# A change to a kernel

A Trainium2 kernel in Tile. Each change is traced through the code before it is run; then its result is given, and at the end why.

## The inputs

From the reference program:

~~~python
D_MODEL = 1024
BATCH = 1
SEQ = 1024
DEPTH = 2
A_HEAD_DIM = 64
A_Q_HEADS = 8
A_KV_HEADS = 2
WINDOW = 128
ROPE_THETA = 10000.0
B_HEADS = 4
B_HEAD_DIM = 128
B_CONV = 4
B_CHUNK = 64
LRU_WIDTH = D_MODEL
LRU_BLOCKS = 4
LRU_CONV = 4
LRU_C = 8.0
D_FF = 4 * D_MODEL
A_Q_W = A_Q_HEADS * A_HEAD_DIM
A_KV_W = A_KV_HEADS * A_HEAD_DIM
B_W = B_HEADS * B_HEAD_DIM
HYB_SPLITS = (A_Q_W, A_KV_W, A_KV_W, 3 * B_W, B_W, B_HEADS, B_HEADS)
HYB_PROJ = A_Q_W + 2 * A_KV_W + 4 * B_W + 2 * B_HEADS
MIX_W = A_Q_W + B_W
N_HYB = (DEPTH + 1) // 2
N_REC = DEPTH // 2
DN_ALPHA = (2 * DEPTH) ** 0.25
DN_BETA = (8 * DEPTH) ** -0.25
LN_EPS = 1e-5
NORM_EPS = 1e-6
kernel_name = 'hybrid_swa_deltanet_rglru_deepnorm_trunk'
~~~

The reference program's inputs, by name, type and shape:

~~~text
x: float32 [1, 1024, 1024]
hyb_w_in: float32 [1, 1024, 2824]
hyb_sinks: float32 [1, 8]
hyb_conv_w: float32 [1, 4, 1536]
hyb_a_log: float32 [1, 4]
hyb_dt_bias: float32 [1, 4]
hyb_norm_w: float32 [1, 128]
hyb_w_out: float32 [1, 1024, 1024]
rec_w_in: float32 [1, 1024, 2048]
rec_conv_w: float32 [1, 4, 1024]
rec_conv_b: float32 [1, 1024]
rec_w_a: float32 [1, 4, 256, 256]
rec_b_a: float32 [1, 1024]
rec_w_x: float32 [1, 4, 256, 256]
rec_b_x: float32 [1, 1024]
rec_lambda: float32 [1, 1024]
rec_w_out: float32 [1, 1024, 1024]
ln1_g: float32 [2, 1024]
ln1_b: float32 [2, 1024]
mlp_w1: float32 [2, 1024, 4096]
mlp_w2: float32 [2, 4096, 1024]
ln2_g: float32 [2, 1024]
ln2_b: float32 [2, 1024]
~~~

## The kernel

This version passes the check below. Parts that the changes do not touch are left out, as marked.

~~~python
from contextlib import ExitStack
import numpy as np
import concourse.bass as bass
from concourse import mybir
from concourse._compat import with_exitstack
F32 = mybir.dt.float32
F32R = mybir.dt.float32r
I32 = mybir.dt.int32
AF = mybir.ActivationFunctionType
ALU = mybir.AluOpType
AX = mybir.AxisListType
PSUM = bass.MemoryType.PSUM
P = 128
D = 1024
T = 1024
CH = 512
# ... lines 17 to 35 stand in the diff
    V, G, S, PE = nc.vector, nc.gpsimd, nc.scalar, nc.tensor
    cpool = ctx.enter_context(tc.tile_pool(name="cpool", bufs=1))
    gpool = ctx.enter_context(tc.tile_pool(name="gpool", bufs=14))
    wpool = ctx.enter_context(tc.tile_pool(name="wpool", bufs=2))
    tpool = ctx.enter_context(tc.tile_pool(name="tpool", bufs=14))
    pmm = ctx.enter_context(tc.tile_pool(name="pmm", bufs=4, space=PSUM))
    pmx = ctx.enter_context(tc.tile_pool(name="pmx", bufs=4, space=PSUM))
    dpool = ctx.enter_context(tc.tile_pool(name="dpool", bufs=1, space=bass.MemoryType.DRAM))
    uid = [0]
    def nm(s):
        uid[0] += 1
        return f"{s}_{uid[0]}"
    def gran(dt=F32):
# ... lines 49 to 54 stand in the diff
        return pmm.tile([P, 512], F32, tag="mm", name=nm("mm"))
    def mx_ps():
        return pmx.tile([P, 512], F32, tag="mx", name=nm("mx"))
    def v4(a):
        return a.rearrange("p (a b) -> p a b", a=4)
    def bc_last(a, n):
# ... lines 61 to 78 stand in the diff
    nsink, nexpa, rcs, rcn, hba, hbx = (kc[:, a:a + n] for a, n in
                                         ((0, 8), (8, 4), (12, 8), (20, 8), (28, 8), (36, 8)))
    V.tensor_scalar(nsink, W["sinks"], -1.0, None, ALU.mult)
    S.activation(nexpa, W["alog"], AF.Exp)
    V.tensor_scalar(nexpa, nexpa, -1.0, None, ALU.mult)
    V.tensor_scalar(hba, W["rba"], 0.5, None, ALU.mult)
    V.tensor_scalar(hbx, W["rbx"], 0.5, None, ALU.mult)
    scp = {}
    def softplus(o, x, n):
        t = cpool.tile([P, 6, 16], F32, name=nm("spt"), tag="spt")[:, :, :n]
        ab, e, d, z, z2, p = (t[:, i, :] for i in range(6))
        V.scalar_tensor_tensor(ab, x, -1.0, x, ALU.mult, ALU.max)
        S.activation(e, ab, AF.Exp, scale=-1.0)
        V.tensor_scalar(d, e, 2.0, None, ALU.add)
# ... lines 93 to 96 left out
        for k in (15, 13, 11, 9, 7, 5, 3):
            V.scalar_tensor_tensor(p, p, 1.0 / k, z2, ALU.add, ALU.mult)
# ... lines 99 to 101 left out
    def rsqrt(w, x, t, scale=1.0):
        V.tensor_scalar(w.bitcast(I32), x.bitcast(I32), -0.5, RSQRT_MAGIC, ALU.mult, ALU.add)
        c = 1.0
        for _ in range(3):
# ... lines 106 to 110 left out
            V.scalar_tensor_tensor(w, t, 3.0 * c * c, w, ALU.subtract, ALU.mult)
            c = -2.0 * c * c * c
        V.tensor_scalar(w, w, scale / c, None, ALU.mult)
    nlam = kc[:, 44:52]
    V.tensor_scalar(nlam, W["lam"], -1.0, None, ALU.mult)
    softplus(rcs, nlam, 8)
    V.tensor_scalar(rcn, rcs, 4.0, None, ALU.mult)
    V.tensor_scalar(rcs, rcs, -4.0, None, ALU.mult)
    wcount = [0]
    def wblock(src, n=1024):
        st = wpool.tile([P, 1024], F32, tag="ws", name=nm("ws"), bufs=3)[:, :n]
        nc.sync.dma_start(st, src)
# ... lines 123 to 128 stand in the diff
            S.copy(h, st)
        if wcount[0] % 4 == 0:
            G.tensor_tensor(l, st, h, ALU.subtract)
# ... lines 132 to 160 stand in the diff
                              I["xT"][:, 2 * k2:2 * k2 + 2, c * CH:(c + 1) * CH])
            for j in range(2):
# ... lines 163 to 178 stand in the diff
                for t in range(NT):
# ... lines 180 to 186 stand in the diff
        nc.scalar.dma_start(t[:, :1024], I["ln"][2 * which:2 * which + 1, :].to_broadcast([P, 1024]))
        nc.scalar.dma_start(t[:, 1024:], I["ln"][2 * which + 1:2 * which + 2, :].to_broadcast([P, 1024]))
        return t
    def layernorm(v, g, yT, n):
        st = cpool.tile([P, 24], F32, tag="lns", name=nm("lns"), bufs=4)
# ... lines 192 to 194 left out
        V.tensor_scalar(st[:, 14:15], st[:, 13:14], LN_EPS, None, ALU.add)
        rsqrt(st[:, 15:16], st[:, 14:15], st[:, 16:17])
        V.scalar_tensor_tensor(v, v, st[:, 12:13], g[:, :1024], ALU.subtract, ALU.mult)
        V.scalar_tensor_tensor(v, v, st[:, 15:16], g[:, 1024:], ALU.mult, ALU.add)
        if yT is not None:
            for q in range(2):
                ps = mx_ps()
                for k in range(4):
                    f = (4 * q + k) * P
                    PE.transpose(ps[:, k * P:(k + 1) * P], v[:, f:f + P], ident)
                h, l = yT.quad(q, n)
                split_ps(h, l, v4(ps))
    def ytile(yg, n):
        return yg[n // 2][:, (n % 2) * 1024:(n % 2 + 1) * 1024]
    def mlp(layer, c, yT, yg):
        w1, w2 = I[f"w1_{layer}"], I[f"w2_{layer}"]
        for e in range(8):
# ... lines 212 to 221 stand in the diff
                sh.append(h)
                sl.append(l)
                yield
            for half in range(2):
                ps = [mm_ps() for _ in range(NT)]
                for p in range(2):
                    wh, wl = wblock(w2[(e * 2 + half) * 2 + p])
                    for j in range(2):
                        f = 2 * p + j
                        for n in range(NT):
                            a, b = n * P, (n + 1) * P
                            mm3(ps[n], sh[f][:, a:b], sl[f][:, a:b], wh[:, j * 512:(j + 1) * 512],
                                wl[:, j * 512:(j + 1) * 512], f == 0, f == 3)
                    if p == 1:
                        for n in range(NT):
                            y = ytile(yg, n)[:, half * 512:(half + 1) * 512]
                            if e == 0:
# ... lines 239 to 276 stand in the diff
        xv = x.rearrange("p (h d) -> p h d", d=32)
        av = a.rearrange("p (h d) -> p h d", d=32)
        bv = b.rearrange("p (h d) -> p h d", d=32)
        G.tensor_tensor(av, xv, cs, ALU.mult)
        V.tensor_tensor(bv, xv, sn, ALU.mult)
# ... lines 282 to 293 stand in the diff
        qT = a
# ... lines 295 to 305 stand in the diff
        mx, nmx, den, es = (sc[:, i * 8:(i + 1) * 8] for i in range(4))
        yield
        pm = []
        for gp in range(2):
            ps = [mx_ps().rearrange("p (g k) -> p g k", g=2) for _ in range(2)]
            for g2 in range(2):
                g = 2 * gp + g2
                for i, (kk, _) in enumerate(keys):
                    for h in range(2):
# ... lines 315 to 321 stand in the diff
                                           ALU.add, ALU.max, mx[:, i:i + 1])
                pm.append(pt)
        V.scalar_tensor_tensor(nmx, mx, -0.125, nsink, ALU.mult, ALU.min)
        V.tensor_tensor(es, W["sinks"], nmx, ALU.add)
        S.activation(es, es, AF.Exp)
        yield
        for m in range(4):
            for g2 in range(2):
                i = 2 * (2 * (m // 2) + g2) + m % 2
                S.activation(pm[m][:, g2, :w], pm[m][:, g2, :w], AF.Exp, bias=nmx[:, i:i + 1], scale=0.125,
                             accum_out=den[:, i:i + 1])
# ... lines 333 to 366 stand in the diff
    def delta_scalars(c, st):
        t = cpool.tile([P, 5, 4, NT], F32, tag="dsc", name=nm("dsc"), bufs=2)
        bl = st["ba"][:, :, 0:4].rearrange("p n h -> p h n")
        al = st["ba"][:, :, 4:8].rearrange("p n h -> p h n")
        beta, g, eG, et, el = (t[:, i] for i in range(5))
        S.activation(beta, bl, AF.Tanh, scale=0.5)
        V.tensor_scalar(beta, beta, 0.5, 0.5, ALU.mult, ALU.add)
        V.tensor_tensor(g, al, bc_last(W["dt"], NT), ALU.add)
        gf = g.rearrange("p h n -> p (h n)")
        softplus(gf, gf, 16)
        V.tensor_tensor(g, g, bc_last(nexpa, NT), ALU.mult)
        ps = mx_ps()
        for i, m in enumerate((U, M1, ones)):
            PE.matmul(ps[:, i * 16:(i + 1) * 16], m, gf, start=True, stop=True)
        S.activation(t[:, 2:5].rearrange("p a h n -> p (a h n)"), ps[:, :48], AF.Exp)
        st["beta"], st["g"], st["eG"], st["et"], st["el"] = beta, g, eG, et, el
# ... lines 383 to 390 stand in the diff
        else:
            G.tensor_scalar(y, raw[:, 0:512], wt(0), bias, ALU.mult, ALU.add)
        G.tensor_tensor(y, y, tmp, ALU.add)
        for j in range(2, 4):
            V.scalar_tensor_tensor(y, raw[:, j:j + 512], wt(j), y, ALU.mult, ALU.add)
    def head_front(c, h, x, d):
        for j, name in enumerate("kqv"):
            ps = proj_fm(I["hin_fm"][h * 4 + j], x)
            i = h * 3 + j
            raw = t2w()
            if c == 0:
                G.memset(raw[:, 0:3], 0.0)
            else:
                G.tensor_copy(raw[:, 0:3], halo[:, i, :])
# ... lines 405 to 413 stand in the diff
            yield
    def head_mid(c, h, st, d, oT, x):
        k, q, vv = d["k"], d["q"], d["v"]
        beta, g, eG, et, el, neG = (st[n][:, h, :] for n in ("beta", "g", "eG", "et", "el", "neG"))
# ... lines 418 to 493 stand in the diff
        for n in range(NT):
            a = slice(n * P, (n + 1) * P)
            pt = mx_ps()
            first = c == 0 and n == 0
            R = sv[:, a]
            if not first:
                PE.matmul(pt[:, 0:P], k[:, a], Sh, start=True, stop=True)
                PE.matmul(pt[:, P:2 * P], q[:, a], Sh, start=True, stop=True)
                V.scalar_tensor_tensor(R, pt[:, 0:P], neG[:, n:n + 1], R, ALU.mult, ALU.add)
                S.activation(O[:, a], pt[:, P:2 * P], AF.Copy, scale=eG[:, n:n + 1])
            PE.matmul(pt[:, 2 * P:3 * P], X[:, a], R, start=True, stop=True)
            S.activation(vt[:, a], pt[:, 2 * P:3 * P], AF.Copy, scale=bb[:, n:n + 1])
            PE.matmul(pt[:, 0:P], kt[:, a], vt[:, a], start=True, stop=True)
            PE.matmul(pt[:, 3 * P:], QK[:, a], vt[:, a], start=True, stop=True)
            if first:
                V.tensor_copy(Sh, pt[:, 0:P])
                V.tensor_copy(O[:, a], pt[:, 3 * P:])
            else:
                V.scalar_tensor_tensor(Sh, Sh, el[:, n:n + 1], pt[:, 0:P], ALU.mult, ALU.add)
# ... lines 513 to 519 stand in the diff
        for n in range(NT):
            a = slice(n * P, (n + 1) * P)
            S.activation(M[:, a], O[:, a], AF.Square, accum_out=sso[:, n:n + 1])
        rq = rho[:, 4:8]
        V.tensor_tensor(v2, sso, rq, ALU.mult)
        V.tensor_tensor(v2, v2, rq, ALU.mult)
        V.tensor_scalar(v2, v2, 1.0 / (128.0 * 128.0), EPS, ALU.mult, ALU.add)
        rsqrt(rs, v2, tmp[:, 0:4], scale=0.5 * 128.0 ** -0.5)
        V.tensor_tensor(rs, rs, rq, ALU.mult)
        G.tensor_tensor(v4(O), v4(O), bc_last(rs, P), ALU.mult)
        ps = mx_ps()
        for n in range(NT):
            a = slice(n * P, (n + 1) * P)
            PE.transpose(ps[:, a], O[:, a], ident)
        V.scalar_tensor_tensor(z, ps, W["nw"], z, ALU.mult, ALU.mult)
        S.copy(oT.h(4 + h), z)
        V.tensor_tensor(oT.l(4 + h), z, oT.h(4 + h), ALU.subtract)
        yield
    rhalo = cpool.tile([P, 8, 3], F32, name="rhalo")
    rlast = cpool.tile([P, 8], F32, name="rlast")
    def rec_block(c, b, x, hT):
        xc, xch, xcl = [], [], []
        for j in range(2):
            i = 2 * b + j
            ps = proj_fm(I["rin"][4 * b + j], x)
            raw = t2w()
            if c == 0:
                G.memset(raw[:, 0:3], 0.0)
            else:
                G.tensor_copy(raw[:, 0:3], rhalo[:, i, :])
            S.copy(raw[:, 3:515], ps)
            if c == 0:
# ... lines 552 to 560 stand in the diff
            xch.append(h)
            xcl.append(l)
            yield
        wh, wl = wblock(I["rg"][b])
        whv = wh.rearrange("p (g k c) -> p g k c", g=2, k=2)
        wlv = wl.rearrange("p (g k c) -> p g k c", g=2, k=2)
        for j in range(2):
            i = 2 * b + j
            gp = []
            for g in range(2):
# ... lines 571 to 574 left out
                gp.append(ps)
            r, a = t2(), t2()
            S.activation(r, gp[0], AF.Tanh, bias=hba[:, i:i + 1], scale=0.5)
            iv = t2()
            S.activation(iv, gp[1], AF.Tanh, bias=hbx[:, i:i + 1], scale=0.5)
            S.activation(a, r, AF.Exp, bias=rcs[:, i:i + 1], scale=rcs[:, i:i + 1])
# ... lines 581 to 593 left out
            ps = proj_fm(I["rin"][4 * b + 2 + j], x)
            g2 = t2()
            S.activation(g2, ps, AF.Square)
            V.scalar_tensor_tensor(g2, g2, 1.0 / GELU_C, ps, ALU.add, ALU.mult)
            S.activation(g2, g2, AF.Tanh, scale=GELU_C * GELU_S)
            V.scalar_tensor_tensor(g2, g2, 1.0, ps, ALU.add, ALU.mult)
            V.scalar_tensor_tensor(g2, g2, 0.5, hh, ALU.mult, ALU.mult)
            S.copy(hT.h(i), g2)
            V.tensor_tensor(hT.l(i), g2, hT.h(i), ALU.subtract)
            yield
    def run(gen):
        for _ in gen:
            pass
    def weave(main, side, n_main, n_side):
        done = 0
        for i, _ in enumerate(main):
            want = (i + 1) * n_side / n_main
            while side is not None and done < want:
                if next(side, "end") == "end":
                    side = None
# ... lines 614 to 653 stand in the diff
            y = ytile(yg, n)
            layernorm(y, g, yT, n)
# ... lines 656 to 687 stand in the diff
def _tm(w, width):
    k, n = w.shape
    return np.ascontiguousarray(
        w.reshape(k // 256, 2, P, n // width, width).transpose(3, 0, 2, 1, 4).reshape(-1, P, 2 * width))
def _layout(inputs):
    a = {k: np.asarray(v) for k, v in inputs.items()}
    r = {}
    x = a["x"][0]
    r["x"] = np.ascontiguousarray(x)
    r["xT"] = np.ascontiguousarray(x.T.reshape(KT, P, T).transpose(1, 0, 2))
    w = a["hyb_w_in"][0]
    qc = np.array([(kv * 4 + g) * 64 + d for g in range(4) for kv in range(2) for d in range(64)])
    r["hin_q"] = _tm(w[:, qc], 512)
    r["hin_kv"] = _tm(np.concatenate([w[:, 512:768], w[:, 2816:2824]], axis=1), 264)
    qkv = w[:, 768:2304]
    cols, taps = [], []
    for h in range(4):
        for off in (512, 0, 1024):
            cols.append(768 + off + h * P + np.arange(P))
# ... lines 707 to 726 left out
    def put(name, v):
        o, n = SM[name]
        sm[:, o:o + n] = v
# ... lines 730 to 735 left out
    for n, k in (("rcb", "rec_conv_b"), ("rba", "rec_b_a"), ("rbx", "rec_b_x"), ("lam", "rec_lambda")):
        put(n, a[k][0].reshape(8, P).T)
    r["small"] = sm
    r["consts"] = _consts()
    return r
def _consts():
    c = np.zeros((P, CM_W), np.float32)
    i = np.arange(P)
    def put(name, v):
        o, n = CM[name]
        c[:, o:o + n] = v
    put("ident", np.eye(P))
    put("U", i[:, None] <= i[None, :])
    put("M1", i[:, None] > i[None, :])
    q, k = i[:, None], i[None, :]
    put("amask", np.concatenate([np.where(k > q, 0.0, NEG), np.where(k <= q, 0.0, NEG)], axis=1))
    half = 32
    f = np.float32
    inv = f(10000.0) ** (-np.arange(half, dtype=f) / f(half))
# ... lines 755 to 763 stand in the diff
    import concourse.tile as _tile
    from concourse.bass_utils import run_bass_kernel_spmd as _run
    nc = _bacc.Bacc("TRN2", target_bir_lowering=False, num_devices=1)
    arrays = _layout(inputs)
    aps = {k: nc.dram_tensor(k, v.shape, mybir.dt.from_np(v.dtype), kind="ExternalInput").ap()
           for k, v in arrays.items()}
    out = nc.dram_tensor("out", (T, D), F32, kind="ExternalOutput").ap()
# ... lines 771 to 773 left out
    return r.results[0]["out"].reshape(1, T, D)
~~~

## The check

Each version is built for the chip and then run in the instruction-level simulator with its race detector on. The run must end, and the outputs must be finite and agree with the reference within bounds. A version can fail by a data race, a semaphore race, a deadlock, NaN or inf, wrong values, a read of memory that it has not written, or a refusal by the build. The simulator fills memory that was never written with NaN and refuses most reads of bytes that still belong to an earlier tile. Tile gives a tile its slot at its first write; tiles of one tag take their slots in the order in which the code first writes them, while other ready work may be reordered; a deadlock over slots is found when the kernel is built.

## Change 1, to the kernel above

~~~diff
--- before.py
+++ after.py
@@ -17,19 +17,22 @@
 NT = CH // P
 KT = D // P
 ALPHA = 4 ** 0.25
+LEAD = 40
+LAG = 3
 LN_EPS = 1e-5
 EPS = 1e-6
 NEG = -1.0e30
 RSQRT_MAGIC = 1597463007.0
 GELU_C = 0.044715
 GELU_S = 0.7978845608028654
-LEVELS = (1, 2, 4, 8, 16, 32, 64)
+LEVELS = (2, 4, 8, 16)
 SM = dict(sinks=(0, 8), alog=(8, 4), dt=(12, 4), nw=(16, 1), hcw=(17, 48), rcw=(65, 32), rcb=(97, 8),
           rba=(105, 8), rbx=(113, 8), lam=(121, 8))
 SM_W = 129
-CM = dict(ident=(0, 128), U=(128, 128), M1=(256, 128), amask=(384, 256), cos=(640, 256), sin=(896, 256))
-CM_LVL = 1152
-CM_W = CM_LVL + len(LEVELS) * 128
+CM = dict(ident=(0, 128), U=(128, 128), M1=(256, 128), amask=(384, 256), cos=(640, 256), sin=(896, 256),
+          blk=(1152, 128), nm1=(1280, 32), eye=(1312, 32))
+CM_LVL = 1344
+CM_W = CM_LVL + len(LEVELS) * 32
 @with_exitstack
 def trunk(ctx: ExitStack, tc, I, out):
     nc = tc.nc
@@ -49,6 +52,8 @@
         return gpool.tile([P, 2048], dt, tag="g", name=nm("g"))
     def t2(dt=F32):
         return tpool.tile([P, 516], dt, tag="t", name=nm("t"))[:, :512]
+    def s2t(dt=F32):
+        return tpool.tile([P, 516], dt, tag="s", name=nm("s"), bufs=10)[:, :512]
     def t2w():
         return tpool.tile([P, 516], F32, tag="t", name=nm("t"))
     def mm_ps():
@@ -61,18 +66,14 @@
         return a.unsqueeze(2).to_broadcast([P, a.shape[1], n])
     def bc_mid(a, n):
         return a.unsqueeze(1).to_broadcast([P, n, a.shape[1]])
-    csb = cpool.tile([P, CM_LVL], F32, name="csb")
-    nc.scalar.dma_start(csb, I["consts"][:, :CM_LVL])
-    lst = gran()[:, :CM_W - CM_LVL]
-    nc.scalar.dma_start(lst, I["consts"][:, CM_LVL:])
-    lsb = cpool.tile([P, CM_W - CM_LVL], mybir.dt.bfloat16, name="lsb")
-    V.tensor_copy(lsb, lst)
+    csb = cpool.tile([P, CM_W], F32, name="csb")
+    nc.scalar.dma_start(csb, I["consts"])
     sm = cpool.tile([P, SM_W], F32, name="sm")
     nc.scalar.dma_start(sm, I["small"])
     C = {k: csb[:, o:o + n] for k, (o, n) in CM.items()}
     W = {k: sm[:, o:o + n] for k, (o, n) in SM.items()}
     ident, U, M1 = C["ident"], C["U"], C["M1"]
-    lvl = {b: lsb[:, i * 128:(i + 1) * 128] for i, b in enumerate(LEVELS)}
+    lvl = {b: csb[:, CM_LVL + i * 32:CM_LVL + (i + 1) * 32] for i, b in enumerate(LEVELS)}
     ones = cpool.tile([P, P], F32, name="ones")
     G.memset(ones, 1.0)
     kc = cpool.tile([P, 64], F32, name="kc")
@@ -123,6 +124,7 @@
         h = wpool.tile([P, 1024], F32R, tag="wh", name=nm("wh"))[:, :n]
         l = wpool.tile([P, 1024], F32R, tag="wl", name=nm("wl"))[:, :n]
         wcount[0] += 1
+        unit()
         if wcount[0] % 3 == 0:
             V.tensor_copy(h, st)
         else:
@@ -132,29 +134,34 @@
         else:
             V.tensor_tensor(l, st, h, ALU.subtract)
         return h, l
+    NOSYNC = mybir.DependencyInfo(mybir.DependencyClass.NoSync, mybir.DependencyReason.SCHED_ONLY)
+    dense = dict(last=None, prev=None)
+    def unit():
+        dense["prev"] = dense["last"]
     def mm3(ps, lh, ll, rh, rl, start, stop):
-        PE.matmul(ps, lh, rh, start=start, stop=False)
+        first = PE.matmul(ps, lh, rh, start=start, stop=False)
+        if dense["prev"] is not None:
+            tc.add_manual_dep(first.ins, dense["prev"].ins.name, NOSYNC, reason="dense order")
         PE.matmul(ps, lh, rl, start=False, stop=False)
-        PE.matmul(ps, ll, rh, start=False, stop=stop)
+        dense["last"] = PE.matmul(ps, ll, rh, start=False, stop=stop)
     class ActT:
         def __init__(self):
-            self.hg = [gran(F32R) for _ in range(2)]
-            self.lg = [gran(F32R) for _ in range(2)]
-        def _v(self, g, k, a, b):
-            return g[k // 4].rearrange("p (k t) -> p k t", k=4)[:, k % 4, a:b]
+            self.g = {}
+        def _g(self, hl, q):
+            if (hl, q) not in self.g:
+                self.g[hl, q] = gran(F32R)
+            return self.g[hl, q].rearrange("p (k t) -> p k t", k=4)
         def h(self, k, a=0, b=CH):
-            return self._v(self.hg, k, a, b)
+            return self._g("h", k // 4)[:, k % 4, a:b]
         def l(self, k, a=0, b=CH):
-            return self._v(self.lg, k, a, b)
+            return self._g("l", k // 4)[:, k % 4, a:b]
         def quad(self, q, n):
             a, b = n * P, (n + 1) * P
-            return (self.hg[q].rearrange("p (k t) -> p k t", k=4)[:, :, a:b],
-                    self.lg[q].rearrange("p (k t) -> p k t", k=4)[:, :, a:b])
+            return self._g("h", q)[:, :, a:b], self._g("l", q)[:, :, a:b]
     def split_ps(h, l, ps):
         S.copy(h, ps)
         V.tensor_tensor(l, ps, h, ALU.subtract)
-    def load_xT(c):
-        x = ActT()
+    def load_xT(c, x):
         for k2 in range(KT // 2):
             st = wpool.tile([P, 1024], F32, tag="ws", name=nm("ws"), bufs=3)[:, :1024]
             nc.sync.dma_start(st.rearrange("p (k t) -> p k t", k=2),
@@ -163,16 +170,18 @@
                 k = 2 * k2 + j
                 S.copy(x.h(k), st[:, j * 512:(j + 1) * 512])
                 V.tensor_tensor(x.l(k), st[:, j * 512:(j + 1) * 512], x.h(k), ALU.subtract)
-        return x
+            yield
     def proj_fm(src, x):
         wh, wl = wblock(src)
         ps = mm_ps()
         for k in range(KT):
             mm3(ps, wh[:, k * P:(k + 1) * P], wl[:, k * P:(k + 1) * P], x.h(k), x.l(k), k == 0, k == KT - 1)
         return ps
-    def proj_tm(srcs, x, n, nk=KT):
+    def proj_tm(srcs, x, n, nk=KT, pre=None):
         ps = [mm_ps() for _ in range(NT)]
         for k2, src in enumerate(srcs):
+            if pre is not None:
+                next(pre, None)
             wh, wl = wblock(src, 2 * n)
             for j in range(2):
                 k = 2 * k2 + j
@@ -180,7 +189,7 @@
                     a, b = t * P, (t + 1) * P
                     mm3(ps[t][:, :n], x.h(k, a, b), x.l(k, a, b), wh[:, j * n:(j + 1) * n],
                         wl[:, j * n:(j + 1) * n], k == 0, k == nk - 1)
-            yield ps
+        return ps
     gb = {}
     def load_gb(which):
         t = gran()
@@ -212,10 +221,9 @@
             sh, sl = [], []
             for f in range(4):
                 ps = proj_fm(w1[e * 4 + f], yT)
-                r = tpool.tile([P, 512], F32, tag="r", name=nm("r"), bufs=2)
+                r = s2t()
                 S.activation(r, ps, AF.Relu)
-                h = tpool.tile([P, 512], F32R, tag="sh", name=nm("sh"), bufs=4)
-                l = tpool.tile([P, 512], F32R, tag="sl", name=nm("sl"), bufs=4)
+                h, l = s2t(F32R), s2t(F32R)
                 S.activation(h, r, AF.Square)
                 G.tensor_tensor(r, r, r, ALU.mult)
                 V.tensor_tensor(l, r, h, ALU.subtract)
@@ -239,38 +247,41 @@
                                 V.scalar_tensor_tensor(y, y, ALPHA, ps[n], ALU.mult, ALU.add)
                             else:
                                 V.tensor_tensor(y, y, ps[n], ALU.add)
-                    yield
-    def out_proj(w, oT, resid, g, yT):
+                yield
+    def out_proj(w, oT, resid, g, yT, res):
         yg = [gran() for _ in range(2)]
+        res["yg"] = yg
         for n in range(NT):
             nc.scalar.dma_start(ytile(yg, n), resid(n))
         for half in range(2):
-            for ps in proj_tm([w[half * 4 + i] for i in range(4)], oT, 512):
-                yield
+            ps = proj_tm([w[half * 4 + i] for i in range(4)], oT, 512)
             for n in range(NT):
                 y = ytile(yg, n)[:, half * 512:(half + 1) * 512]
                 V.scalar_tensor_tensor(y, y, ALPHA, ps[n], ALU.mult, ALU.add)
+            yield
         for n in range(NT):
             layernorm(ytile(yg, n), g, yT, n)
-        out_proj.yg = yg
+            yield
     att = dict(kT=None, v=None)
-    def attn_proj(c, x, st):
-        for ps in proj_tm([I["hin_q"][i] for i in range(4)], x, 512):
-            yield
-        st["q"] = []
-        for n in range(NT):
-            q = t2()
-            S.copy(q, ps[n])
-            st["q"].append(q)
-        for ps in proj_tm([I["hin_kv"][i] for i in range(4)], x, 264):
-            yield
+    def q_proj(c, x, st):
+        ps = proj_tm([I["hin_q"][i] for i in range(4)], x, 512)
+        qg = gran()
+        st["q"] = [qg[:, n * 512:(n + 1) * 512] for n in range(NT)]
+        for n in range(NT):
+            S.copy(st["q"][n], ps[n])
+        yield
+    def kv_proj(c, x, st, pre):
+        ps = proj_tm([I["hin_kv"][i] for i in range(4)], x, 264, pre=pre)
         st["ba"] = cpool.tile([P, NT, 8], F32, tag="ba", name=nm("ba"), bufs=2)
-        st["kv"] = []
-        for n in range(NT):
-            kv = cpool.tile([P, 256], F32, tag="kv", name=nm("kv"), bufs=5)
-            S.copy(kv, ps[n][:, :256])
+        st["k"] = cpool.tile([P, NT, P], F32, tag="kraw", name=nm("kraw"))
+        st["v"] = []
+        for n in range(NT):
+            v = cpool.tile([P, P], F32, tag="vraw", name=nm("vraw"), bufs=5)
+            S.copy(st["k"][:, n, :], ps[n][:, :128])
+            S.copy(v, ps[n][:, 128:256])
             S.copy(st["ba"][:, n, :], ps[n][:, 256:264])
-            st["kv"].append(kv)
+            st["v"].append(v)
+        yield
     def rope(x, nh, t, a, b):
         cs = C["cos"].rearrange("p (t d) -> p t d", t=8)[:, t, :].unsqueeze(1).to_broadcast([P, 2 * nh, 32])
         sn = C["sin"].rearrange("p (t d) -> p t d", t=8)[:, t, :].unsqueeze(1).to_broadcast([P, 2 * nh, 32])
@@ -282,12 +293,15 @@
         x4, a4, b4 = (z.rearrange("p (h s d) -> p h s d", s=2, d=32) for z in (x, a, b))
         V.tensor_tensor(x4[:, :, 0, :], a4[:, :, 0, :], b4[:, :, 1, :], ALU.subtract)
         V.tensor_tensor(x4[:, :, 1, :], a4[:, :, 1, :], b4[:, :, 0, :], ALU.add)
-    def attn_block(c, n, st, oT):
+    def bass_gh(a, m):
+        v = a.rearrange("p (gp g h) -> p gp g h", gp=2, g=2)
+        return v[:, m // 2, :, m % 2]
+    def attn_block(c, n, st, oT, tl):
         t = c * NT + n
-        q, kv = st["q"][n], st["kv"][n]
-        a, b = t2(), t2()
+        q, kr, vr = st["q"][n], st["k"][:, n, :], st["v"][n]
+        a, b = tl(), tl()
         rope(q, 8, t, a, b)
-        rope(kv[:, :128], 2, t, a[:, :128], b[:, :128])
+        rope(kr, 2, t, a[:, :128], b[:, :128])
         ps = mx_ps()
         for g in range(4):
             PE.transpose(ps[:, g * P:(g + 1) * P], q[:, g * P:(g + 1) * P], ident)
@@ -295,11 +309,11 @@
         S.copy(qT, ps)
         kT = cpool.tile([P, P], F32, tag="kT", name=nm("kT"), bufs=3)
         ps = mx_ps()
-        PE.transpose(ps[:, :P], kv[:, :128], ident)
+        PE.transpose(ps[:, :P], kr, ident)
         V.tensor_copy(kT, ps[:, :P])
         pk, pv = att["kT"], att["v"]
-        keys = ([(pk, pv)] if pk is not None else []) + [(kT, kv)]
-        att["kT"], att["v"] = kT, kv
+        keys = ([(pk, pv)] if pk is not None else []) + [(kT, vr)]
+        att["kT"], att["v"] = kT, vr
         k0 = 2 - len(keys)
         w = len(keys) * P
         sc = cpool.tile([P, 40], F32, tag="asc", name=nm("asc"), bufs=2)
@@ -315,7 +329,7 @@
                         PE.matmul(ps[h][:, g2, i * P:(i + 1) * P], qT[h * 64:(h + 1) * 64, g * P:(g + 1) * P],
                                   kk[h * 64:(h + 1) * 64, :], start=True, stop=True)
             for h in range(2):
-                pt = t2().rearrange("p (g k) -> p g k", g=2)
+                pt = tl().rearrange("p (g k) -> p g k", g=2)
                 for g2 in range(2):
                     i = 2 * (2 * gp + g2) + h
                     V.tensor_tensor_reduce(pt[:, g2, :w], ps[h][:, g2, :w], C["amask"][:, k0 * P:], 1.0, NEG,
@@ -333,34 +347,21 @@
         V.tensor_tensor(den, den, es, ALU.add)
         V.reciprocal(den, den)
         yield
+        for m in range(4):
+            r = bass_gh(den, m).unsqueeze(2).to_broadcast([P, 2, w])
+            G.tensor_tensor(pm[m][:, :, :w], pm[m][:, :, :w], r, ALU.mult)
         po = mx_ps()
-        for m in range(4):
-            ps = mx_ps()
-            for g2 in range(2):
-                for i in range(len(keys)):
-                    j = 2 * g2 + i
-                    PE.transpose(ps[:, j * P:(j + 1) * P], pm[m][:, g2, i * P:(i + 1) * P], ident)
-            pT = pm[m].rearrange("p h k -> p (h k)")
-            cp = S.copy if m % 2 else V.tensor_copy
-            if len(keys) == 2:
-                cp(pT, ps)
-            else:
-                cp(pT[:, 0:P], ps[:, 0:P])
-                cp(pT[:, 2 * P:3 * P], ps[:, 2 * P:3 * P])
-            for g2 in range(2):
-                hd = 2 * (2 * (m // 2) + g2) + m % 2
-                for i, (_, vv) in enumerate(keys):
-                    j = 2 * g2 + i
-                    PE.matmul(po[:, hd * 64:(hd + 1) * 64], pT[:, j * P:(j + 1) * P],
-                              vv[:, P + (m % 2) * 64:P + (m % 2 + 1) * 64], start=(i == 0), stop=(i == len(keys) - 1))
-        o = q
-        V.tensor_tensor(o.rearrange("p (h d) -> p h d", d=64), po.rearrange("p (h d) -> p h d", d=64),
-                        bc_last(den, 64), ALU.mult)
-        ps = mx_ps()
-        for g in range(4):
-            PE.transpose(ps[:, g * P:(g + 1) * P], o[:, g * P:(g + 1) * P], ident)
+        for i, (_, vv) in enumerate(keys):
+            for h in range(2):
+                ps = mx_ps()
+                for g in range(4):
+                    PE.transpose(ps[:, g * P:(g + 1) * P], pm[2 * (g // 2) + h][:, g % 2, i * P:(i + 1) * P], ident)
+                pT = tl()
+                (S.copy if h else V.tensor_copy)(pT, ps)
+                PE.matmul(po[h * 64:(h + 1) * 64, :], vv[:, h * 64:(h + 1) * 64], pT, start=(i == 0),
+                          stop=(i == len(keys) - 1))
         h, l = oT.quad(0, n)
-        split_ps(h, l, v4(ps))
+        split_ps(h, l, v4(po))
         yield
     halo = cpool.tile([P, 12, 3], F32, name="halo")
     Sst = [cpool.tile([P, P], F32, name=f"S{h}") for h in range(4)]
@@ -383,8 +384,7 @@
         neG = cpool.tile([P, 4, NT], F32, tag="neG", name=nm("neG"), bufs=2)
         V.tensor_scalar(neG, eG, -1.0, None, ALU.mult)
         st["neG"] = neG
-    def conv4(raw, y, wt, bias=None):
-        tmp = t2()
+    def conv4(raw, y, tmp, wt, bias=None):
         G.tensor_scalar(tmp, raw[:, 1:513], wt(1), None, ALU.mult)
         if bias is None:
             G.tensor_scalar(y, raw[:, 0:512], wt(0), None, ALU.mult)
@@ -405,9 +405,8 @@
             S.copy(raw[:, 3:515], ps)
             if c == 0:
                 G.tensor_copy(halo[:, i, :], raw[:, 512:515])
-            y = t2()
-            conv4(raw, y, lambda k: W["hcw"][:, i * 4 + k:i * 4 + k + 1])
-            u = t2()
+            y, u = t2(), t2()
+            conv4(raw, y, u, lambda k: W["hcw"][:, i * 4 + k:i * 4 + k + 1])
             S.activation(u, y, AF.Tanh, scale=0.5)
             V.scalar_tensor_tensor(u, u, 1.0, y, ALU.add, ALU.mult)
             d[name] = u
@@ -418,76 +417,106 @@
         sc = cpool.tile([P, 64], F32, tag="hsc", name=nm("hsc"), bufs=2)
         s2, rho, tmp = sc[:, 0:8], sc[:, 8:16], sc[:, 16:24]
         sh, bb, sso, v2, rs = (sc[:, 24 + 4 * i:28 + 4 * i] for i in range(5))
-        ps = mx_ps()
+        XC = t2()
+        Bc, Xc, Tc, Mc = (XC[:, i * P:(i + 1) * P] for i in range(4))
+        kt = t2()
         for i, u in enumerate((k, q)):
-            sq = t2()
-            S.activation(sq, u, AF.Square)
+            ps = mx_ps()
             for n in range(NT):
-                PE.matmul(ps[:, 4 * i + n:4 * i + n + 1], sq[:, n * P:(n + 1) * P], ones[:, 0:1], start=True, stop=True)
-        V.tensor_scalar(s2, ps[:, :8], 4.0 * EPS, None, ALU.add)
+                PE.transpose(ps[:, n * P:(n + 1) * P], u[:, n * P:(n + 1) * P], ident)
+            if i == 0:
+                V.tensor_tensor(v4(kt), v4(ps), bc_last(et, P), ALU.mult)
+            for n in range(NT):
+                S.activation(XC[:, n * P:(n + 1) * P], ps[:, n * P:(n + 1) * P], AF.Square,
+                             accum_out=s2[:, 4 * i + n:4 * i + n + 1])
+        V.tensor_scalar(s2, s2, 4.0 * EPS, None, ALU.add)
         rsqrt(rho, s2, tmp)
         V.scalar_tensor_tensor(sh, s2[:, 0:4], 0.5, rho[:, 0:4], ALU.mult, ALU.mult)
         V.tensor_tensor(bb, rho[:, 0:4], rho[:, 0:4], ALU.mult)
         V.tensor_tensor(bb, bb, beta, ALU.mult)
         yield
-        ps = mx_ps()
-        for n in range(NT):
-            PE.transpose(ps[:, n * P:(n + 1) * P], k[:, n * P:(n + 1) * P], ident)
-        kt = t2()
-        V.tensor_tensor(v4(kt), v4(ps), bc_last(et, P), ALU.mult)
+        E = t2()
+        G.tensor_tensor(v4(E), bc_mid(U, 4), bc_last(g, P), ALU.mult)
+        ps = mx_ps()
+        PE.matmul(ps, M1, E, start=True, stop=True)
+        S.activation(E, ps, AF.Exp)
+        pk = mx_ps()
+        for n in range(NT):
+            PE.matmul(pk[:, n * P:(n + 1) * P], k[:, n * P:(n + 1) * P], k[:, n * P:(n + 1) * P], start=True, stop=True)
+        pq = mx_ps()
+        for n in range(NT):
+            PE.matmul(pq[:, n * P:(n + 1) * P], k[:, n * P:(n + 1) * P], q[:, n * P:(n + 1) * P], start=True, stop=True)
+        yield
+        QK = t2()
+        V.tensor_tensor(QK, pq, E, ALU.mult)
+        G.tensor_tensor(v4(QK), v4(QK), bc_mid(U, 4), ALU.mult)
+        B = E
+        for n in range(NT):
+            a = slice(n * P, (n + 1) * P)
+            V.scalar_tensor_tensor(B[:, a], pk[:, a], bb[:, n:n + 1], E[:, a], ALU.mult, ALU.mult)
         ps = mx_ps()
         for n in range(NT):
             PE.transpose(ps[:, n * P:(n + 1) * P], vv[:, n * P:(n + 1) * P], ident)
         sv = vv
         V.tensor_tensor(v4(sv), v4(ps), bc_last(sh, P), ALU.mult)
-        E = t2()
-        G.tensor_tensor(v4(E), bc_mid(U, 4), bc_last(g, P), ALU.mult)
-        ps = mx_ps()
-        PE.matmul(ps, M1, E, start=True, stop=True)
-        S.activation(E, ps, AF.Exp)
-        G.tensor_tensor(v4(E), v4(E), bc_mid(U, 4), ALU.mult)
-        yield
-        pq = mx_ps()
-        for n in range(NT):
-            PE.matmul(pq[:, n * P:(n + 1) * P], k[:, n * P:(n + 1) * P], q[:, n * P:(n + 1) * P], start=True, stop=True)
-        QK = t2()
-        V.tensor_tensor(QK, pq, E, ALU.mult)
-        pk = mx_ps()
-        for n in range(NT):
-            PE.matmul(pk[:, n * P:(n + 1) * P], k[:, n * P:(n + 1) * P], k[:, n * P:(n + 1) * P], start=True, stop=True)
-        G.tensor_tensor(v4(E), v4(E), bc_last(bb, P), ALU.mult)
-        B = E
-        V.tensor_tensor(B, pk, E, ALU.mult)
-        yield
-        ps = mx_ps()
-        for n in range(NT):
-            PE.transpose(ps[:, n * P:(n + 1) * P], B[:, n * P:(n + 1) * P], ident)
-        M, X, Tm = t2(), t2(), t2()
-        V.tensor_tensor(v4(M), v4(ps), bc_mid(lvl[1], 4), ALU.mult)
-        G.tensor_tensor(v4(Tm), bc_mid(ident, 4), v4(M), ALU.subtract)
-        ps = mx_ps()
-        for n in range(NT):
-            PE.transpose(ps[:, n * P:(n + 1) * P], Tm[:, n * P:(n + 1) * P], ident)
-        V.tensor_copy(X, ps)
-        yield
-        for b in LEVELS[1:]:
+        yield
+        Bcv, Xcv, Tcv, Mcv = (z.rearrange("p (n c) -> p n c", n=4) for z in (Bc, Xc, Tc, Mc))
+        Bv = v4(B)
+        grp = [slice(32 * i, 32 * i + 32) for i in range(4)]
+        for i in range(4):
+            (S.copy if i % 2 else G.tensor_copy)(Bcv[grp[i]], Bv[grp[i], :, grp[i]])
+        V.tensor_tensor(Xcv, Bcv, bc_mid(C["nm1"], 4), ALU.mult)
+        V.tensor_tensor(Xcv, Xcv, bc_mid(C["eye"], 4), ALU.add)
+        V.transpose(Tc, Xc)
+        for b in LEVELS:
             ps = mx_ps()
             for n in range(NT):
-                a = slice(n * P, (n + 1) * P)
-                PE.matmul(ps[:, a], B[:, a], Tm[:, a], start=True, stop=True)
-            V.tensor_tensor(v4(M), v4(ps), bc_mid(lvl[b], 4), ALU.mult)
-            p3 = mx_ps()
+                for i in range(4):
+                    PE.matmul(ps[grp[i], n * 32:n * 32 + 32], Bcv[grp[i], n, :], Tcv[grp[i], n, :], start=True, stop=True)
+            V.tensor_tensor(Mcv, ps[:, :P].rearrange("p (n c) -> p n c", n=4), bc_mid(lvl[b], 4), ALU.mult)
             for n in range(NT):
-                a = slice(n * P, (n + 1) * P)
-                PE.matmul(p3[:, a], M[:, a], X[:, a], start=True, stop=True)
-            if b != LEVELS[-1]:
-                p2 = mx_ps()
-                for n in range(NT):
-                    a = slice(n * P, (n + 1) * P)
-                    PE.matmul(p2[:, a], X[:, a], M[:, a], start=True, stop=True)
-                V.tensor_tensor(Tm, Tm, p2, ALU.subtract)
-            V.tensor_tensor(X, X, p3, ALU.subtract)
-            yield
+                for i in range(4):
+                    PE.matmul(ps[grp[i], P + n * 32:P + n * 32 + 32], Mcv[grp[i], n, :], Xcv[grp[i], n, :], start=True,
+                              stop=True)
+            V.tensor_tensor(Xc, Xc, ps[:, P:2 * P], ALU.subtract)
+            V.transpose(Tc, Xc)
+            yield
+        X = t2()
+        Xv = v4(X)
+        V.tensor_tensor(X.rearrange("p (n b c) -> p n b c", n=4, b=4), Xcv.unsqueeze(2).to_broadcast([P, 4, 4, 32]),
+                        C["blk"].rearrange("p (b c) -> p b c", b=4).unsqueeze(1).to_broadcast([P, 4, 4, 32]), ALU.mult)
+        ps = mx_ps()
+        psv = ps[:, :P].rearrange("p (n c) -> p n c", n=4)
+        for e in (0, 2):
+            for n in range(NT):
+                PE.matmul(psv[grp[e + 1], n, :], Bv[grp[e], n, grp[e + 1]], Tcv[grp[e], n, :], start=True, stop=True)
+        V.tensor_copy(Mcv[grp[1]], psv[grp[1]])
+        S.copy(Mcv[grp[3]], psv[grp[3]])
+        for e in (0, 2):
+            for n in range(NT):
+                PE.matmul(ps[grp[e], P + n * 32:P + n * 32 + 32], Mcv[grp[e + 1], n, :], Xcv[grp[e + 1], n, :], start=True,
+                          stop=True)
+        ps2v = ps[:, P:2 * P].rearrange("p (n c) -> p n c", n=4)
+        V.tensor_scalar(Xv[grp[0], :, grp[1]], ps2v[grp[0]], -1.0, None, ALU.mult)
+        S.activation(Xv[grp[2], :, grp[3]], ps2v[grp[2]], AF.Copy, scale=-1.0)
+        yield
+        TT = t2()
+        Tq = TT[0:64, 0:256].rearrange("p (n c) -> p n c", n=4)
+        Mq = TT[64:128, 0:256].rearrange("p (n c) -> p n c", n=4)
+        ps = mx_ps()
+        for n in range(NT):
+            PE.transpose(ps[0:64, n * 64:n * 64 + 64], Xv[0:64, n, 0:64], ident[0:64, 0:64])
+        V.tensor_copy(TT[0:64, 0:256], ps[0:64, 0:256])
+        ps = mx_ps()
+        for n in range(NT):
+            PE.matmul(ps[64:128, n * 64:n * 64 + 64], Bv[0:64, n, 64:128], Tq[:, n, :], start=True, stop=True)
+        V.tensor_copy(TT[64:128, 0:256], ps[64:128, 0:256])
+        ps = mx_ps()
+        for n in range(NT):
+            PE.matmul(ps[0:64, n * 64:n * 64 + 64], Mq[:, n, :], Xv[64:128, n, 64:128], start=True, stop=True)
+        V.tensor_scalar(Xv[0:64, :, 64:128], ps[0:64, 0:256].rearrange("p (n c) -> p n c", n=4), -1.0, None, ALU.mult)
+        yield
+        M, Tm = XC, E
         vt = M
         O = Tm
         Sh = Sst[h]
@@ -513,7 +542,7 @@
                 V.tensor_tensor(O[:, a], O[:, a], pt[:, 3 * P:], ALU.add)
             yield
         ps = proj_fm(I["hin_fm"][h * 4 + 3], x)
-        z = t2()
+        z = TT
         S.activation(z, ps, AF.Tanh, scale=0.5)
         V.scalar_tensor_tensor(z, z, 1.0, ps, ALU.add, ALU.mult)
         yield
@@ -552,9 +581,10 @@
                 G.tensor_copy(rhalo[:, i, :], raw[:, 512:515])
             y = t2()
             wt = lambda k: W["rcw"][:, i * 4 + k:i * 4 + k + 1]
-            conv4(raw, y, wt, W["rcb"][:, i:i + 1])
             h = t2(F32R)
             l = t2(F32R)
+            tmp = t2()
+            conv4(raw, y, tmp, wt, W["rcb"][:, i:i + 1])
             S.copy(h, y)
             V.tensor_tensor(l, y, h, ALU.subtract)
             xc.append(y)
@@ -614,40 +644,38 @@
                 done += 1
         if side is not None:
             run(side)
-    def hybrid(c, x, oT, st):
-        yield from attn_proj(c, x, st)
-        delta_scalars(c, st)
+    def heads(c, st, x, oT, fill):
         d = [dict() for _ in range(4)]
-        f = head_front(c, 0, x, d[0])
-        for n in range(NT):
-            for _ in attn_block(c, n, st, oT):
-                yield
-            if n > 0 and next(f, "end") != "end":
-                yield
-        yield from f
+        yield from head_front(c, 0, x, d[0])
         for h in range(4):
+            st["h"] = h
             f = head_front(c, h + 1, x, d[h + 1]) if h < 3 else iter(())
             for i, _ in enumerate(head_mid(c, h, st, d[h], oT, x)):
                 yield
                 if i >= 2 and i % 3 == 0 and next(f, "end") != "end":
                     yield
+                if next(fill, "end") != "end":
+                    yield
             yield from f
-    N_HYB = 8 + 4 + 16 + 16 + 4 * 17
-    N_MLP = 64
-    N_REC = 4 * 6
-    y2 = [dpool.tile([CH, D], F32, name=f"y2_{c}", tag=f"y2_{c}") for c in range(2)]
-    xT = [load_xT(0), None]
-    st = [dict(), dict()]
-    oT = [ActT(), None]
-    hyA = hybrid(0, xT[0], oT[0], st[0])
-    run(hyA)
-    xT[1] = load_xT(1)
-    g = load_gb(0)
-    yT = ActT()
-    run(out_proj(I["hout"], oT[0], lambda n: I["x"][n * P:(n + 1) * P, :], g, yT))
-    ygA, yTA = out_proj.yg, yT
-    oT[1] = ActT()
-    weave(mlp(0, 0, yTA, ygA), hybrid(1, xT[1], oT[1], st[1]), N_MLP - 4, N_HYB)
+        st["h"] = 4
+    def attention(c, x, st, oT, tl):
+        yield from q_proj(c, x, st)
+        for n in range(NT):
+            yield from attn_block(c, n, st, oT, tl)
+    def hybrid(c, x, oT, st, overlap):
+        yield from kv_proj(c, x, st, load_xT(c, x))
+        delta_scalars(c, st)
+        a = attention(c, x, st, oT, s2t if overlap else t2)
+        if overlap:
+            yield from heads(c, st, x, oT, a)
+            yield from a
+        else:
+            yield from heads(c, st, x, oT, iter(()))
+            yield from a
+    def mixed_in(w, oT, resid, which, res):
+        g = load_gb(which)
+        res["yT"] = ActT()
+        yield from out_proj(w, oT, resid, g, res["yT"], res)
     def ln2(layer, yg, c, yT, spill):
         g = load_gb(2 * layer + 1)
         for n in range(NT):
@@ -656,32 +684,43 @@
             dst = y2[c] if spill else out
             r0 = n * P if spill else c * CH + n * P
             nc.scalar.dma_start(dst[r0:r0 + P, :], y)
-    g = load_gb(0)
-    yT = ActT()
-    run(out_proj(I["hout"], oT[1], lambda n: I["x"][CH + n * P:CH + (n + 1) * P, :], g, yT))
-    ygB, yTB = out_proj.yg, yT
-    y2TA = ActT()
-    ln2(0, ygA, 0, y2TA, True)
+            yield
+    def seq(*gs):
+        for g in gs:
+            yield from g
     def rec(c, x, hT):
         for b in range(4):
             yield from rec_block(c, b, x, hT)
-    hT = ActT()
-    weave(mlp(0, 1, yTB, ygB), rec(0, y2TA, hT), N_MLP - 8, N_REC)
-    g = load_gb(2)
-    yT = ActT()
-    run(out_proj(I["rout"], hT, lambda n: y2[0][n * P:(n + 1) * P, :], g, yT))
-    ygA, yTA = out_proj.yg, yT
-    y2TB = ActT()
-    ln2(0, ygB, 1, y2TB, True)
-    hT = ActT()
-    weave(mlp(1, 0, yTA, ygA), rec(1, y2TB, hT), N_MLP - 8, N_REC)
-    g = load_gb(2)
-    yT = ActT()
-    run(out_proj(I["rout"], hT, lambda n: y2[1][n * P:(n + 1) * P, :], g, yT))
-    ygB, yTB = out_proj.yg, yT
-    ln2(1, ygA, 0, None, False)
-    run(mlp(1, 1, yTB, ygB))
-    ln2(1, ygB, 1, None, False)
+    y2 = [dpool.tile([CH, D], F32, name=f"y2_{c}", tag=f"y2_{c}") for c in range(2)]
+    xT = [ActT(), ActT()]
+    oT = [ActT(), ActT()]
+    st = [dict(), dict()]
+    r = [[dict(), dict()], [dict(), dict()]]
+    def xres(c):
+        return lambda n: I["x"][c * CH + n * P:c * CH + (n + 1) * P, :]
+    def y2res(c):
+        return lambda n: y2[c][n * P:(n + 1) * P, :]
+    N_HYB = 1 + 1 + 16 + 12 + 4 * 17
+    hyA = hybrid(0, xT[0], oT[0], st[0], True)
+    hyB = seq(hybrid(1, xT[1], oT[1], st[1], False), mixed_in(I["hout"], oT[1], xres(1), 0, r[0][1]))
+    nb = 0
+    for _ in hyA:
+        ph = st[0].get("h")
+        if ph == 4 or (ph == 3 and nb < 4):
+            next(hyB)
+            nb += 1
+    run(mixed_in(I["hout"], oT[0], xres(0), 0, r[0][0]))
+    weave(mlp(0, 0, r[0][0]["yT"], r[0][0]["yg"]), hyB, 48, N_HYB + 6 - nb)
+    def rec_side(c):
+        hT, yT = ActT(), ActT()
+        yield from ln2(0, r[0][c]["yg"], c, yT, True)
+        yield from rec(c, yT, hT)
+        yield from mixed_in(I["rout"], hT, y2res(c), 2, r[1][c])
+    N_REC = 4 + 4 * 6 + 6
+    weave(mlp(0, 1, r[0][1]["yT"], r[0][1]["yg"]), rec_side(0), 48 - 8, N_REC)
+    weave(mlp(1, 0, r[1][0]["yT"], r[1][0]["yg"]), rec_side(1), 48 - 8, N_REC)
+    weave(mlp(1, 1, r[1][1]["yT"], r[1][1]["yg"]), ln2(1, r[1][0]["yg"], 0, None, False), 48, 48)
+    run(ln2(1, r[1][1]["yg"], 1, None, False))
 def _fm(w):
     k, n = w.shape
     return np.ascontiguousarray(w.reshape(k // P, P, n // P, P).transpose(2, 1, 0, 3).reshape(n // P, P, k))
@@ -755,9 +794,13 @@
     ang = np.arange(T, dtype=f)[:, None] * inv[None, :].astype(f)
     put("cos", np.cos(ang).astype(f).reshape(8, P, 32).transpose(1, 0, 2).reshape(P, 256))
     put("sin", np.sin(ang).astype(f).reshape(8, P, 32).transpose(1, 0, 2).reshape(P, 256))
+    put("blk", q // 32 == k // 32)
+    r, c32 = (i % 32)[:, None], np.arange(32)[None, :]
+    put("eye", r == c32)
+    put("nm1", np.where((r % 2 == 0) & (c32 == r + 1), -1.0, 0.0))
     for j, b in enumerate(LEVELS):
-        m = (q // (2 * b) == k // (2 * b)) & (q % (2 * b) >= b) & (k % (2 * b) < b)
-        c[:, CM_LVL + j * 128:CM_LVL + (j + 1) * 128] = m
+        m = (r // (2 * b) == c32 // (2 * b)) & (r % (2 * b) >= b) & (c32 % (2 * b) < b)
+        c[:, CM_LVL + j * 32:CM_LVL + (j + 1) * 32] = m
     return c
 def kernel(**inputs):
     import concourse.bacc as _bacc
~~~

### Trace

1. Hunks in order.
 - Constants: `LEVELS` becomes (2,4,8,16); `blk`, `nm1`, `eye` added; `CM_W` = 1344+128 = 1472.
 - Tiles: tag `s` (10 slots) replaces `r`/`sh`/`sl`; `lsb` goes.
 - `wblock`/`mm3`: NoSync edges in PE order.
 - `ActT`: grans made lazily. `load_xT` becomes a generator, driven by `pre`.
 - `mlp`, `out_proj`: yields moved. `q_proj`/`kv_proj` split, with `kraw` (1) and `vraw` (5).
 - `attn_block`: probabilities normalised first, output accumulated transposed in `po`.
 - `conv4`: `tmp` passed in.
 - `head_mid`: compact 32-wide inverse, then 64 and 128 merges.
 - Driver: chunk 1 starts inside head 3 of chunk 0.
 - `_consts`: new masks.

2. Space. `csb` 5888 bytes replaces 4608+1792 = 6400. `vraw`+`kraw` take 2560+2048 = 4608 against 5120. Tag `s` takes about 10×2064 = 20640 against 20480. The sum shrinks slightly; PSUM stays at 4+4 banks.

3. Dense edges. `dense["prev"]` is always a matmul traced earlier, so each edge points back in program order, on one engine. Slot waits resolved by traced order cannot form a cycle with it. Whether `SCHED_ONLY` exists is not printed; nothing speaks against it.

4. Does `kv_proj` read x before it is loaded? `next(pre, None)` runs k2 = 0,1,2,3, one before each `wblock`. Step k2 writes x.h/x.l(2·k2, 2·k2+1), exactly what that trip reads. Four trips cover K = 8, and `q_proj` and heads come later.

5. Attention fill in chunk 0. Attention has 1+4·4 = 17 steps. `head_mid` yields 3 + 4 levels + 2 merges + 4 recurrence + 2 = 15 printed, each drawing one fill. The fill ends early in head 1. Chunk 1's `kv_proj` is traced at h = 3, so `kraw` with one slot is fully read in the trace by then. `vraw`: c0's n=3 tile plus four new ones make 5 of 5.

6. Tag `t`, 14 slots. `head_mid` holds k, q, vv, XC, kt, E, QK, X, TT = 9. The front's third step, after i = 9, adds two kept u tiles and raw, y, u: 14, which just fits. At head 3 of chunk 0, `nb` reaches 4 by i = 3: 7 tiles plus 2+3 = 12, later 9+3 = 12. In `rec_block`, `tmp` is transient as before, with the same total.

7. Tag `s`. In `mlp` at f = 3: 6 kept + r, h, l = 9. In attention: a, b, four pm, then pT one by one; at most 10.

8. Tag `g`, 14 slots.
 - hyA: xT0 4 + oT0 4 + xT1 4 = 12, `qg` already dead.
 - `mixed_in` 0: oT0 4, xT1 4, g 1, yg 2 = 11; yT's 4 come as oT0 dies.
 - weave 1: yT 4 + yg 2 + xT1 4 + oT1 upper quad 2 + qg 1 = 13; xT1 ends before attention writes oT's lower quad. Then `mixed_in` 1: 6+4+1+2 = 13.
 - `rec_side`: ln2 6+2+1+4 = 13; rec 6+4+4 = 14, exactly full; then 6+4+1+2 = 13.
 Every first write finds a slot whose old readers are all traced earlier.

9. Tag `mx`, 4 slots. `pk` and `pq` live across one yield. An attention step in that gap holds at most two score tiles, or `po` plus one `ps`: 4. `delta_scalars` needs one.

10. Attention values. `pm[2*(g//2)+h][:, g%2]` matches the index m = 2gp+h, g = 2gp+g2. `bass_gh(den, m)` picks gp·4+g2·2+h, the column that `accum_out` wrote. `po[h*64+d, g*128+q]` equals the old transposed o. Accumulation: `start=(i == 0)` for h = 0 clears quadrants 0–1, h = 1 clears 2–3. PSUM (Partial Sum Buffer) in the Trainium skill gives the clear as bank × written quadrants, so the open groups stay apart. With one key, `[:, :, :w]` and i = 0 touch only written columns.

11. Unmasked B. E below the diagonal is exp(0) = 1, so B holds finite junk there. Is it read into the result? `nm1` keeps only (even r, r+1). In level b, T is block diagonal of size b; masked rows lie in the second half and T's rows in the first, so only upper B counts. The merges read `Bv[grp[e], n, grp[e + 1]]` and `Bv[0:64, n, 64:128]`, purely upper. QK gets its own U mask.

12. Inverse arithmetic. Xc = I − B on pairs, Tc its 32×32 block transposes, which the DVE does per block. M = mask(BᵀT), X −= MᵀX; after b = 16, blocks of 32 are done. Merge: M = B12ᵀT11, X12 = −MᵀX22 = −X11·B12·X22. The 64 step is the same, T11 transposed by PE. `blk` spreads Xc and zeroes the rest. The row-norm sums from transposed Square give the same columns 4i+n.

13. Partition legality. Each matmul's operands start together at 0/32/64/96. Vector instructions take at most one PSUM input. GpSimd copies SBUF only. TT[64:128, 0:256] is written before `Mq` is read; z later fills all of TT. E serves as O only after B's last matmul; XC as vt after Mc, Xc.

14. Row tiles in one bank. `ps[grp[i], ...]` takes row tile i into quadrant i; the merge takes rows 0, 2 to quadrants 1, 3 and rows 1, 3 to quadrants 0, 2. TensorE writes from different row tiles thus share a bank, never a quadrant of one tile. The PSUM page measured the error for such writes in one bank × quadrant, but also quotes the vendor forbidding the bank as a whole. This stays the riskiest place. Engine reads between the phases are serialised per bank by Tile.

15. DRAM and state. y2 is written in `ln2` before `y2res` reads; `halo` is written in chunk 0's fronts before chunk 1's; `Sst` goes in head order. `res["yT"]` and `res["yg"]` are set before mlp takes them, since the run or weave before has finished.

16. Weighing: no certain fault. The tight counts (t 14, g 14, vraw 5, mx 4) fit. The riskiest access is the 32-row matmuls into one bank, closed by `ps[grp[i], ...]` keeping each row tile in its own quadrant. The forecast is a pass.

Verdict before the run: it passes the check (chance of passing: 77 in 100).

### Result

The version passed the check.

## Why change 1 passed

A near version deadlocked:

~~~text
DeadlockException: Deadlock detected!
Tile wh_111_888 (needed by I-890, InstTensorCopy from kernel.py::131) is waiting for a slot of tag 'wh' of pool 'wpool' (bufs=2); all of that tag's slots are held by wh_83_653, wh_90_697.
Tile mm_85_657 (needed by I-658, InstMatmult from kernel.py::142) is waiting for a slot of tag 'mm' of pool 'pmm' (bufs=4); all of that tag's slots are held by mm_62_486, mm_63_487, mm_64_488, mm_65_489.
Tile ws_220_1528 (needed by I-1529, InstDMACopy from kernel.py::123) is waiting for a slot of tag 'ws' of pool 'wpool' (bufs=3); all of that tag's slots are held by ws_110_886, ws_137_1035, ws_170_1217.
[cut]
~~~

From that version to this one (the hunks that bear on the fault; 6 others are left out):

~~~diff
--- before.py
+++ after.py
@@ -190,5 +190,5 @@
                     mm3(ps[t][:, :n], x.h(k, a, b), x.l(k, a, b), wh[:, j * n:(j + 1) * n],
                         wl[:, j * n:(j + 1) * n], k == 0, k == nk - 1)
-            yield ps
+        return ps
     gb = {}
     def load_gb(which):
@@ -248,5 +248,5 @@
                             else:
                                 V.tensor_tensor(y, y, ps[n], ALU.add)
-                    yield
+                yield
     def out_proj(w, oT, resid, g, yT, res):
         yg = [gran() for _ in range(2)]
@@ -255,22 +255,22 @@
             nc.scalar.dma_start(ytile(yg, n), resid(n))
         for half in range(2):
-            for ps in proj_tm([w[half * 4 + i] for i in range(4)], oT, 512):
-                yield
+            ps = proj_tm([w[half * 4 + i] for i in range(4)], oT, 512)
             for n in range(NT):
                 y = ytile(yg, n)[:, half * 512:(half + 1) * 512]
                 V.scalar_tensor_tensor(y, y, ALPHA, ps[n], ALU.mult, ALU.add)
+            yield
         for n in range(NT):
             layernorm(ytile(yg, n), g, yT, n)
+            yield
     att = dict(kT=None, v=None)
     def q_proj(c, x, st):
-        for ps in proj_tm([I["hin_q"][i] for i in range(4)], x, 512):
-            yield
+        ps = proj_tm([I["hin_q"][i] for i in range(4)], x, 512)
         qg = gran()
         st["q"] = [qg[:, n * 512:(n + 1) * 512] for n in range(NT)]
         for n in range(NT):
             S.copy(st["q"][n], ps[n])
+        yield
     def kv_proj(c, x, st, pre):
-        for ps in proj_tm([I["hin_kv"][i] for i in range(4)], x, 264, pre=pre):
-            yield
+        ps = proj_tm([I["hin_kv"][i] for i in range(4)], x, 264, pre=pre)
         st["ba"] = cpool.tile([P, NT, 8], F32, tag="ba", name=nm("ba"), bufs=2)
         st["k"] = cpool.tile([P, NT, P], F32, tag="kraw", name=nm("kraw"))
~~~

The easiest break was the four-slot tag `mm` under `mm3`'s NoSync chain. A generator that pauses with four `mm` tiles open lets another unit be traced between its trips. That unit then needs a fifth slot, while the chain puts the group's remaining matmuls behind it.

The near version did this. Counting `nm` calls gives `mm_62` to `mm_65` as `q_proj`'s tiles, drawn as `fill` after `head_mid`'s first yield. Three trips later, `head_front` for head 1 takes `wh_83` and `mm_85`. `wh_90` is `q_proj`'s fourth trip. `mm_85` waits for a slot of 62 to 65. Those are released only after the fourth trip's matmuls and the copies, and that trip's first matmul carries an edge to the last matmul of `mm_85`'s unit. `wh_83` and `wh_90` stay held, so `wh_111` and the `ws` tile starve behind them. The message prints the holders and waiters; the edge that closes the loop is read from the code.

This version runs `proj_tm` to `return ps`, traces the `S.copy` reads, and only then yields. `kv_proj`, `out_proj` and the second half of `mlp` do likewise. No yield leaves an `mm` tile whose last access is still to be traced. The rule comes from the code and the message: four slots, and order edges that follow tracing.

The trace in hindsight. The forecast was right, but the main risk was not closed. Step 3 says "Slot waits resolved by traced order cannot form a cycle with it", and no later step tests that condition for tags `mm` or `wh`; step 2 only states 4+4 banks. The near version has the same backward edges, yet its four held `mm` tiles had readers still to be traced. Recounts agree: 17 attention steps, 15 `head_mid` yields, 14 slots at the peak of tags `t` and `g`. Step 3's open point on `SCHED_ONLY` is settled by the build. Step 14's doubt, different row tiles writing different quadrants of one bank, passed the simulator, but the vendor's statement in the PSUM page still forbids the shared bank at the same time; on a chip it is not run.

To carry over. When generators are interleaved and matmul units are chained in traced order, check at each yield that the tiles of a PSUM tag that still have matmuls or reads to be traced, together with those that the work traced in between holds at once, fit the tag's slots.
